# A change to a kernel

A Trainium2 kernel in raw Bass. Each change is traced through the code before it is run; then its result is given, and at the end why.

## The inputs

From the reference program:

~~~python
D_MODEL = 1024
BATCH = 1
SEQ = 1024
DEPTH = 1
DEC_BATCH = 1
DEC_SEQ = 32
PAST_LEN = 2048
CHUNK = 64
D_MIX = D_MODEL
D_MLSTM = D_MIX // 2
N_MLSTM_HEADS = 4
DH = D_MLSTM // N_MLSTM_HEADS
D_POOL = D_MIX - D_MLSTM
POOL_WINDOWS = (2, 4, 8, 16)
N_POOL_GROUPS = len(POOL_WINDOWS)
D_POOL_GROUP = D_POOL // N_POOL_GROUPS
POOL_STATE = max(POOL_WINDOWS) - 1
D_IN = 4 * D_MLSTM + 2 * N_MLSTM_HEADS + D_POOL
N_EXPERT_GROUPS = 4
EXPERTS_PER_GROUP = 4
N_EXPERTS = N_EXPERT_GROUPS * EXPERTS_PER_GROUP
TOP_K_INNER = 2
D_EXPERT = 512
EPS = 1e-6
M_INIT = -1e30
kernel_name = "hymba_mlstm_multipool_hiermoe_stream_step"
_drawn_inputs = setup_inputs
def setup_inputs(seed: int = 0) -> dict:
    key = jax.random.key(seed)
    ks = jax.random.split(key, 24)
    f32 = jnp.float32
    H = N_MLSTM_HEADS
    def nrm(k, shape, scale):
        return jax.random.normal(k, shape, f32) * scale
    b_gates = jnp.concatenate([nrm(ks[8], (DEPTH, H), 0.1),
                               jnp.linspace(3.0, 6.0, H, dtype=f32)[None, :] + nrm(ks[9], (DEPTH, H), 0.1)], axis=-1)
    return {
        'x_prompt': nrm(ks[0], (BATCH, SEQ, D_MODEL), 1.0),
        'x_sample': nrm(ks[1], (DEC_BATCH, DEC_SEQ, D_MODEL), 1.0),
        'state_mlstm_C': nrm(ks[2], (DEPTH, DEC_BATCH, H, DH, DH), 0.05),
        'state_mlstm_n': nrm(ks[3], (DEPTH, DEC_BATCH, H, DH), 0.05),
        'state_mlstm_m': nrm(ks[4], (DEPTH, DEC_BATCH, H), 1.0),
        'cache_pool': nrm(ks[5], (DEPTH, DEC_BATCH, POOL_STATE, D_POOL), 1.0),
        'norm1_g': 1.0 + nrm(ks[6], (DEPTH, D_MODEL), 0.02),
        'w_in': nrm(ks[7], (DEPTH, D_MODEL, D_IN), D_MODEL ** -0.5),
        'b_gates': b_gates,
        'mh_norm_g': 1.0 + nrm(ks[10], (DEPTH, D_MLSTM), 0.02),
        'pool_w': nrm(ks[11], (DEPTH, N_POOL_GROUPS, D_POOL_GROUP, D_POOL_GROUP), D_POOL_GROUP ** -0.5),
        'pool_scale': 1.0 + nrm(ks[12], (DEPTH, D_POOL), 0.1),
        'w_out': nrm(ks[13], (DEPTH, D_MIX, D_MODEL), D_MIX ** -0.5),
        'norm2_g': 1.0 + nrm(ks[14], (DEPTH, D_MODEL), 0.02),
        'w_router_group': nrm(ks[15], (DEPTH, D_MODEL, N_EXPERT_GROUPS), D_MODEL ** -0.5),
        'b_router_group': nrm(ks[16], (DEPTH, N_EXPERT_GROUPS), 0.01),
        'w_router_expert': nrm(ks[17], (DEPTH, D_MODEL, N_EXPERTS), D_MODEL ** -0.5),
        'b_router_expert': nrm(ks[18], (DEPTH, N_EXPERTS), 0.01),
        'w_gate': nrm(ks[19], (DEPTH, N_EXPERTS, D_MODEL, D_EXPERT), D_MODEL ** -0.5),
        'w_up': nrm(ks[20], (DEPTH, N_EXPERTS, D_MODEL, D_EXPERT), D_MODEL ** -0.5),
        'w_down': nrm(ks[21], (DEPTH, N_EXPERTS, D_EXPERT, D_MODEL), D_EXPERT ** -0.5),
        'norm_f_g': 1.0 + nrm(ks[22], (D_MODEL,), 0.02),
    }
def setup_inputs(seed=0):
    import zlib
    import numpy as np
    out = dict(_drawn_inputs(seed))
    spreads = {}
    factors = {'mh_norm_g': 3.517,
     'b_router_group': 5.02,
     'b_router_expert': 25.015,
     'norm_f_g': 8.017,
     'norm2_g': 3.296}
    for name, (base, spread) in spreads.items():
        noise = np.random.default_rng([zlib.crc32(name.encode()), seed]).standard_normal(out[name].shape)
        drawn = base * np.exp(spread * noise) if base else spread * noise
        out[name] = jnp.asarray(drawn.astype(out[name].dtype))
    for name, factor in factors.items():
        out[name] = (out[name] * factor).astype(out[name].dtype)
    return out
~~~

## The kernel

This version passes the check below. Parts that the changes do not touch are left out, as marked.

~~~python
import concourse.bass as bass
from concourse import mybir
from contextlib import ExitStack
def hymba_step(nc, x_prompt, x_sample, state_C, state_n, state_m, cache_pool, norm1_g, w_in, b_gates,
               mh_norm_g, pool_w, pool_scale, w_out, norm2_g, w_rg, b_rg, w_re, b_re,
               w_gate, w_up, w_down, norm_f_g,
               y_prompt, y_sample, C_prompt, n_prompt, m_prompt, pool_prompt,
               C_sample, n_sample, m_sample, pool_sample):
    F32, I32, U32 = mybir.dt.float32, mybir.dt.int32, mybir.dt.uint32
    ALU, ACT, AX = mybir.AluOpType, mybir.ActivationFunctionType, mybir.AxisListType
    P = 128
    D = x_prompt.shape[2]
    SEQ, DEC = x_prompt.shape[1], x_sample.shape[1]
    H, DH = state_C.shape[2], state_C.shape[3]
# ... lines 15 to 18 left out
    NE, FE = w_gate.shape[1], w_gate.shape[3]
# ... lines 20 to 27 left out
    DECP = 1
    TILE = [0, NT - 1] + list(range(1, NT - 1))
    ROWS = [DEC if t == DECP else P for t in range(NT)]
    START = [TILE[t] * P for t in range(NT)]
# ... lines 32 to 35 left out
    NP, RP, NQ = 5, 30, 4
    BLOCK = NP * RP
    PIECE = D // NQ
    MAXB = -(-TOK // BLOCK)
    CAP = MAXB * BLOCK
    SLOTS = ((BLOCK, 1), (BLOCK, 1), (P, 5), (136, 2), (140, 2))
    NS = sum(n for _, n in SLOTS)
    LR, FX = P, NE - 2
    SIZES = [n for n, count in SLOTS for _ in range(count)] + [BLOCK] * (FX - NS) + [LR] * 2
    SHORT = SIZES[:FX].count(P)
    def longer_than(j0):
        return sum(1 for n in SIZES[:j0 - 1] if n > P)
    NB = 2 * NE + 1
    assert NB >= NE + max((2 * TOK - m * min(SIZES)) // BLOCK + m for m in range(NE + 1))
    assert CAP >= min(SIZES) + -(-(TOK - min(SIZES)) // BLOCK) * BLOCK
    TABLE = -(-(NE * CAP + 32 * NP) // P) * P
    NR = EG + NE
    YB = (5, 6)
    YS = 7
    ZP = PIECE + 4
# ... lines 56 to 59 left out
    ids_d = nc.dram_tensor("ids_d", [TABLE, 2], F32).ap()
    h2_d = nc.dram_tensor("h2_d", [TOK + 1, D], F32).ap()
    ab_d = nc.dram_tensor("ab_d", [2, H, P], F32).ap()
    z_d = nc.dram_tensor("z_d", [TOK + 1, NQ * ZP], F32).ap()
    z_q = z_d.rearrange("t (q d) -> (t q) d", q=NQ)
    ctx = ExitStack()
    with ctx:
        def sb(name, shape, dt=F32):
            return ctx.enter_context(nc.sbuf_tensor(name, shape, dt))
        def sem(name):
            return ctx.enter_context(nc.semaphore(name))
# ... lines 71 to 76 left out
        xbuf = sb("xbuf", [P, 4, D])
# ... lines 78 to 141 left out
        fs = sb("fs", [P, 5, NT + 2])
# ... lines 143 to 158 left out
        tab = sA[0:1, :, :].rearrange("p h t -> p (h t)")[:, 0:(NB + 1 - FX) * NE].rearrange("p (j e) -> p j e", e=NE)
        cube = dexp[:, :, :].rearrange("p h t -> p (h t)").rearrange("p (a e f) -> p a e f", a=2, e=NE)
        kwf = kw[:, :, :].rearrange("p h d -> p (h d)")
        big = kwf[:, 0:NE * MAXB].rearrange("p (e k) -> p e k", e=NE)
        vec = kwf[:, 128:128 + 12 * NE].rearrange("p (a e) -> p a e", e=NE)
        tabf = kwf[0:1, 320:320 + 3 * (NB + 1)]
        picks = sig[:, 0, 0:NT * NE].rearrange("p (t e) -> p t e", t=NT)
        tabi = sb("tabi", [1, 2 * (NB + 1) + 3], I32)
        off = 2 * KD * FE + KF * D
        xg = wout[:, 0:2, :].rearrange("p a b -> p (a b)")[:, 0:NP * PIECE].rearrange("p (a d) -> p a d", a=NP)
        xgT = wout[:, 2:4, :].rearrange("p a b -> p (a b)")[:, 0:KD * NP * 32].rearrange(
            "p (k i a) -> p k i a", k=KD, a=NP)
        xgN = wout[:, 2:4, :].rearrange("p a b -> p (a b)")[:, 0:KD * NP * 32].rearrange("p (k n) -> p k n", k=KD)
        hid = win[:, off:off + KF * BLOCK].rearrange("p (k n) -> p k n", k=KF)
        off += KF * BLOCK
        sgl = win[:, off:off + 2 * BLOCK].rearrange("p (k n) -> p k n", k=2)
        off += 2 * BLOCK
        xgS = win[:, off:off + KD * NP * 32].rearrange("p (k a i) -> p k a i", k=KD, a=NP)
        assert off + KD * NP * 32 <= 15 * D
        PICKED = (LAST - 1, LAST)
        xp = [win[:, (15 + i) * D:(16 + i) * D].rearrange("p (k f) -> p k f", k=KD) for i in range(2)]
        xg1 = win[:, 17 * D:17 * D + NP * PIECE].rearrange("p (a d) -> p a d", a=NP)
        pick = [win[:, 19 * D + i * BLOCK:19 * D + (i + 1) * BLOCK].rearrange("p (a i) -> p a i", a=NP) for i in range(2)]
        PICKB = ((2, 0, 3), (3, 3, 6), (0, 6, 8))
        room = wout[:, 4:6, :].rearrange("p a b -> p (a b)")
        Z = room[:, 0:(NQ + 1) * ZP].rearrange("p (q d) -> p q d", q=NQ + 1)
        ZN = xbuf[:, :, :].rearrange("p a d -> p (a d)")[:, 0:(NQ + 1) * ZP].rearrange("p (q d) -> p q d", q=NQ + 1)
# ... lines 186 to 191 stand in the diff
        tok = few[:, 0:4].rearrange("p (a n) -> p a n", n=2)
        ug, gi, u, gap, out_of_range, us, ub = (few[:, 4 + 2 * n:6 + 2 * n] for n in range(7))
        gi = gi.bitcast(I32)
        zi = few[:, 18:20].bitcast(I32)
        osi = few[:, 20:24].bitcast(I32)
        own = few[:, 24:28].bitcast(I32)
        ss4 = few[0:32, 28:32]
        tokn = few[:, 32:36].rearrange("p (a n) -> p a n", n=2)
        seen = Z[:, 0:NQ + 1:NQ, PIECE]
        body = ZN[:, 0:NQ, 0:PIECE]
        B = [ctx.enter_context(nc.psum_tensor(f"bank{i}", [P, 512], F32)) for i in range(8)]
        def bank(i, rows, a, b):
            return B[i][0:rows, 0:a * b].rearrange("p (a b) -> p a b", a=a)
        x_in = [sem(f"x_in{i}") for i in range(4)]
        names = ["win_v", "win_o", "win_q", "win_k", "win_gu", "wout_in", "g1_in", "ident_ready", "small_in", "late_in", "ids_zeroed", "h2_filled",
                 "consts", "pool_step", "act_step", "dve_step",
                 "rs0", "xn_ready", "xT_done", "hT_ready", "v_done", "v_ready", "o_done", "eo_ready",
                 "sig_ready", "q_done", "q_ready", "k_done", "k_ready", "g_read", "gz_ready",
                 "gexp", "gu1", "gln", "gl_ready", "gT_done", "gT_read", "scan_ready", "hexp",
                 "hmT_done", "hmt_ready", "dec4_ready", "dec_done", "dcy_ready", "ab_out", "ab_in", "d_ready", "st_done",
                 "p_ready", "pt_ready", "kt_done", "kw_ready", "num_done", "upd_done", "nsb_ready",
                 "state_ready", "hv_ready", "hs0", "hm_ready", "hmt2_done", "mixa_ready", "u_done",
                 "u_ready", "dlt_ready", "pm_done", "mixb_ready", "out0_done", "out_done", "x1_ready", "rs20",
                 "xn2_ready", "x1_stored", "h2_stored", "h2T_done", "h2T_ready", "lo_done", "lgT_ready", "lg_done",
                 "lo_read", "rexp_in", "rexp", "route_ready", "rank_done", "rank_read", "slot_ready",
                 "scat0", "scat1", "hist_done", "hist_ready", "ul_ready", "ulT_done", "ul_out", "nT_done", "nT_out",
                 "stores", "table_ready"]
        S = {n: sem(n) for n in names}
        gathered = sem("gathered")
        first = [sem(f"first{c}") for c in range(NP)]
        tok_in, gi_ready, base_in, idx_ready = sem("tok_in"), sem("gi_ready"), sem("base_in"), sem("idx_ready")
# ... lines 223 to 229 stand in the diff
        ids_in, idt_ready = sem("ids_in"), sem("idt_ready")
        xt_raw, gx_ready = sem("xt_raw"), sem("gx_ready")
        gu_half, gu_done = sem("gu_half"), sem("gu_done")
        silu_ready, hid_ready, d0_used = sem("silu_ready"), sem("hid_ready"), sem("d0_used")
        dn_done = sem("dn_done")
        def hT_of(t, k):
            return hT[:, k, P:PAIR] if t == DECP else hT[:, k, 0:P]
        def m_before(t):
            return m0p[:, :] if t == 0 else m0s[:, :] if t == DECP else mfin[:, (TILE[t] - 1) % 2:(TILE[t] - 1) % 2 + 1]
        def m_after(t):
            c = 2 if t == DECP else TILE[t] % 2
            return mfin[:, c:c + 1]
        PAIRED = ((4, 0), (6, 1), (2, 5))
        def pair_of(which, t, n):
            b3, b1 = PAIRED[which]
            c0, c1 = (P, PAIR) if t == DECP else (0, P)
            return (B[b3][:, 0:3 * PAIR].rearrange("p (a b) -> p a b", a=3)[:, :, c0:c1] if n == 0
                    else B[b1][:, 0:PAIR].rearrange("p (a b) -> p a b", a=1)[:, :, c0:c1])
        def turn_a(t):
            return 2 + t % 2
        def turn_b(t):
            return 3 - t % 2
        def out_bank(t, n):
            return turn_b(t) if t == DECP else (turn_b(t), turn_a(t))[n] if t == 0 else (turn_a(t), turn_b(t))[n]
# ... lines 254 to 258 left out
        def after(eng, name, count):
            eng.wait_ge(S[name], count)
# ... lines 261 to 263 left out
        def _(sp):
            def load_x(t):
                src = x_prompt[0, START[t]:START[t] + P, :] if t != DECP else x_sample[0, :, :]
                sp.dma_start(xbuf[0:ROWS[t], t % 4, :], src).then_inc(x_in[t % 4], 16)
# ... lines 268 to 274 left out
            def small(dst, src):
                sp.dma_start(dst, src, allow_slow_non_contiguous=True).then_inc(S["small_in"], 16)
# ... lines 277 to 283 left out
            def late(dst, src):
                sp.dma_start(dst, src, allow_slow_non_contiguous=True).then_inc(S["late_in"], 16)
# ... lines 286 to 298 left out
            sp.dma_start(z_d[TOK, D:NQ * ZP].rearrange("(p n) -> p n", n=D // P), wr[0:2, 0, NR:NR + D // P]).then_inc(S["ids_zeroed"], 16)
            load_x(3)
            def load_gate_up(e, half):
                for n, (dst, src) in enumerate(((wg, w_gate), (wu, w_up))):
                    sp.dma_start(dst[:, half * KH:(half + 1) * KH, :],
                                 src[0, bass.ds(e, 1), :, :].rearrange(
# ... lines 305 to 320 left out
            for t in range(NT):
# ... lines 322 to 331 left out
                sp.dma_start(z_d[START[t]:START[t] + R, :].rearrange("p (q d) -> p q d", q=NQ)[:, :, 0:PIECE],
                             xbuf[0:R, t % 4, :].rearrange("p (q d) -> p q d", q=NQ)).then_inc(S["x1_stored"], 16)
# ... lines 334 to 350 left out
            sp.dma_start(nfg, norm_f_g.rearrange("(a d) -> a d", a=1).broadcast_to([P, D])).then_inc(nf_in, 16)
            sp.dma_start(nfq, norm_f_g.rearrange("(q d) -> q d", q=NQ).unsqueeze(1).broadcast_to([NQ, 32, PIECE])).then_inc(nf_in, 16)
            after(sp, "table_ready", 1)
            nblocks = sp.value_load(tabi[0:1, 2 * (NB + 1):2 * (NB + 1) + 1], min_val=NE, max_val=NB)
            sooner = sp.value_load(tabi[0:1, 2 * (NB + 1) + 1:2 * (NB + 1) + 2], min_val=NE - 3, max_val=NB - 3)
            with sp.Fori(3, nblocks + 1) as j:
                e = sp.value_load(tabi[0:1, bass.ds(j - 1, 1)], min_val=0, max_val=NE - 1)
# ... lines 358 to 365 left out
        def _(pool):
# ... lines 367 to 373 left out
            g.affine_select(out=ident[:, :], in_=ident[:, :], compare_op=ALU.not_equal, fill=1.0,
                                 base=0, pattern=[[-1, P]], channel_multiplier=1).then_inc(S["ident_ready"], 1)
# ... lines 376 to 379 left out
            link(g.affine_select(out=ustrict[:, :], in_=ones[:, :], compare_op=ALU.is_gt, fill=0.0,
                                 base=0, pattern=[[1, P]], channel_multiplier=-1))
            link(g.memset(wr[:, :, NR:32], 0.0))
            link(g.memset(stk[:, :], 0.0))
            for q in range(4):
                link(g.affine_select(out=stk[:, :], in_=stk[:, :], compare_op=ALU.not_equal, fill=1.0,
                                     base=-32 * q, pattern=[[-1, NR]], channel_multiplier=1))
# ... lines 387 to 393 left out
            link(g.iota(ioi[:, :], pattern=[[1, 64]], base=0, channel_multiplier=0))
            link(g.iota(tokid[:, :], pattern=[[NQ * P, NT]], base=0, channel_multiplier=NQ))
# ... lines 396 to 398 left out
            link(g.iota(tokid[:, 0:1], pattern=[[0, 1]], base=0, channel_multiplier=1))
            link(g.tensor_copy(fs[:, 3, 0:1], tokid[:, 0:1]))
            link(g.tensor_scalar(fs[:, 4, 0:1], qf[:, :], 32.0, None, ALU.mult))
            link(g.tensor_tensor(fs[:, 3, 0:1], fs[:, 3, 0:1], fs[:, 4, 0:1], ALU.subtract))
            for c, r in enumerate(RS):
                link(g.memset(past[:, c, 0:1], 0.0))
                link(g.tensor_scalar(past[:, c, 1:2], fs[:, 3, 0:1], float(r), 4 * FAR, ALU.is_ge, ALU.mult))
# ... lines 406 to 436 left out
            def causal(t):
                R = ROWS[t]
                after(pool, "p_ready", t + 1)
                g.affine_select(out=dexp[0:R, :, 0:R], in_=dexp[0:R, :, 0:R], compare_op=ALU.is_ge, fill=0.0,
                                base=0, pattern=[[0, H], [1, R]], channel_multiplier=-1).then_inc(S["pt_ready"], 1)
            def scatter(t):
                R = ROWS[t]
                after(pool, "slot_ready", t + 1)
                for n, name in enumerate(("scat0", "scat1")):
                    g.indirect_dma_start(out=ids_d, out_offset=bass.IndirectOffsetOnAxis(
                        ap=slots[0:R, n, t:t + 1].bitcast(U32), axis=0),
                        in_=ent[0:R, n, t, :], in_offset=None).then_inc(S[name], 16)
# ... lines 449 to 451 left out
            def gather_tokens(to, dst=xg, pieces=range(NP)):
                for c in pieces:
                    g.indirect_dma_start(out=dst[:, c, :], out_offset=None, in_=h2_q,
                                         in_offset=bass.IndirectOffsetOnAxis(ap=idt[:, c:c + 1].bitcast(U32), axis=0)
                                         ).then_inc(to[c], 16)
            def load_ids(row):
                src = ids_d[bass.ds(row, 32 * NP), :].rearrange("(i a) n -> i (a n)", a=NP)
                pool.dma_start(idraw.rearrange("p a n -> p (a n)"), src.unsqueeze(0).broadcast_to([NQ, 32, 2 * NP])
# ... lines 460 to 488 left out
            def stand(c):
                c = side[0] + (c or 9)
                g.tensor_tensor(pad[:, c:c + 1], pad[:, 0:1], pad[:, 0:1], ALU.mult)
            def fetch_block(j, pieces=range(NP)):
                pool.wait_ge(ids_in, 16 * j)
                pool.wait_ge(xt_raw, NP + j - 2)
                stand(4)
                add_quarter()
                pool.wait_ge(idt_ready, j)
                stand(1)
                gather_tokens([gathered] * NP, xg, pieces)
            def fetch_base(j):
                pool.wait_ge(gi_ready, j)
                stand(2)
                g.indirect_dma_start(out=Z[:, 0:NQ, :].rearrange("p q d -> p (q d)"), out_offset=None, in_=z_d,
                                     in_offset=bass.IndirectOffsetOnAxis(ap=gi[:, 0:1].bitcast(U32), axis=0)).then_inc(base_in, 16)
                g.indirect_dma_start(out=Z[:, NQ, :], out_offset=None, in_=z_q,
                                     in_offset=bass.IndirectOffsetOnAxis(ap=gi[:, 1:2].bitcast(U32), axis=0)).then_inc(base_in, 16)
            def keep_sums(j, n):
                pool.wait_ge(y_read, j + 1)
                stand(3)
                pool.wait_ge(idx_ready, j)
                stand(6)
                g.indirect_dma_start(out=z_d, out_offset=bass.IndirectOffsetOnAxis(ap=zi[:, 0:1].bitcast(U32), axis=0),
                                     in_=ZN[:, 0:NQ, :].rearrange("p q d -> p (q d)"), in_offset=None,
                                     bounds_check=TOK - 1, oob_is_err=False).then_inc(z_main, 16)
                if n > P:
                    g.indirect_dma_start(out=z_q, out_offset=bass.IndirectOffsetOnAxis(ap=zi[:, 1:2].bitcast(U32), axis=0),
                                         in_=ZN[:, NQ, :], in_offset=None,
                                         bounds_check=NQ * TOK - 1, oob_is_err=False).then_inc(z_over, 16)
            def sums_kept(j, n, longer):
                pool.wait_ge(z_main, 16 * j)
# ... lines 521 to 529 stand in the diff
                stand(8)
# ... lines 531 to 543 stand in the diff
            load_ids(CAP)
            fetch_block(2)
            after(pool, "x1_stored", 16 * NT)
            pool.wait_ge(seen_zeroed, 16)
            fetch_base(1)
            after(pool, "table_ready", 1)
            nblocks = pool.value_load(tabi[0:1, 2 * (NB + 1):2 * (NB + 1) + 1], min_val=NE, max_val=NB)
            sooner = pool.value_load(tabi[0:1, 2 * (NB + 1) + 1:2 * (NB + 1) + 2], min_val=NE - 3, max_val=NB - 3)
            spare = pool.value_load(tabi[0:1, 2 * (NB + 1) + 2:2 * (NB + 1) + 3], min_val=NE - 4 - SHORT, max_val=NB - 4 - SHORT)
            def row_of(j):
                return pool.value_load(tabi[0:1, bass.ds(j + NB, 1)], min_val=0, max_val=NE * CAP)
            load_ids(row_of(3))
            fetch_block(3)
            def turn(j, n, n_last, longer, more=True):
                if more:
                    load_ids(row_of(j + 3))
                if n_last:
                    store_rows(j - 1, n_last, longer - (n_last > P))
                keep_sums(j, n)
                if more:
                    fetch_block(j + 3, range(3))
                sums_kept(j, n, longer)
                fetch_base(j + 1)
                if more:
                    gather_tokens([gathered] * NP, xg, range(3, NP))
            turn(1, SLOTS[0][0], 0, 0)
            j0 = 2
            for n, count in SLOTS[1:]:
                turn(j0, n, SIZES[j0 - 2], longer_than(j0))
                if count > 1:
                    with pool.Fori(j0 + 1, j0 + count) as j:
                        turn(j, n, n, longer_than(j0) if n == P else j - (j0 - longer_than(j0)))
                j0 += count
            with pool.Fori(NS + 1, sooner + 1) as j:
                turn(j, BLOCK, BLOCK, j - 1 - SHORT)
            side[0] = 10
            turn(spare + SHORT + 2, BLOCK, BLOCK, spare + 1, False)
            side[0] = 0
            turn(sooner + 2, LR, BLOCK, spare + 2, False)
            side[0] = 10
            store_rows(sooner + 2, LR, spare + 2)
# ... lines 585 to 591 stand in the diff
        @block.scalar
        def _(act):
            step = [0]
            def link(ins):
                step[0] += 1
                ins.then_inc(S["act_step"], 1)
                act.wait_ge(S["act_step"], step[0])
            a = nc.scalar
            def rsqrt_start(src, rows, c, n, scale, done):
                link(a.activation(sm[0:rows, c:c + n], src, ACT.Ln, bias=epst[0:rows, :], scale=scale))
                a.activation(sm[0:rows, c + n:c + 2 * n], sm[0:rows, c:c + n], ACT.Exp, scale=-0.5).then_inc(S[done], 1)
            def norm_in(t):
                R = ROWS[t]
                act.wait_ge(x_in[t % 4], 16 * (t // 4 + 1))
                after(act, "xn_ready", t)
                after(act, "xT_done", t)
                link(a.activation(xn[0:R, :], xbuf[0:R, t % 4, :], ACT.Square, accum_out=sm[0:R, 0:1]))
                rsqrt_start(sm[0:R, 0:1], R, 1, 1, 1.0 / D, "rs0")
            def v_out(t):
                R, b = ROWS[t], t % 2
                after(act, "v_done", t + 1)
                if t == DECP:
                    for h in range(H):
                        last = a.activation(vaug[0:R, b, h, 0:DH], B[turn_a(t)][R * h:R * h + R, 0:DH], ACT.Copy)
# ... lines 616 to 694 left out
            def norm_2(t):
# ... lines 696 to 699 left out
                link(a.activation(xn2[0:R, :], xbuf[0:R, t % 4, :], ACT.Square, accum_out=sm[0:R, 8:9]))
                rsqrt_start(sm[0:R, 8:9], R, 9, 1, 1.0 / D, "rs20")
            def picked_rows(t):
                a.activation(xp[t - PICKED[0]], xbuf[:, t % 4, :].rearrange("p (f k) -> p k f", k=KD), ACT.Copy
# ... lines 704 to 709 left out
            for i in range(NT + 2):
# ... lines 711 to 745 left out
                if i == 3:
                    act.dma_start(z_q[0:NQ * TOK, PIECE:ZP].rearrange("(p n) d -> p n d", p=P),
                                  wr[:, 0, NR:NR + ZP - PIECE].unsqueeze(1).broadcast_to([P, NQ * TOK // P, ZP - PIECE])).then_inc(seen_zeroed, 16)
# ... lines 749 to 767 left out
            def silus(j, n):
                for f in range(KF):
                    act.wait_ge(gu_done, 4 * j + (f + 1))
                    act.wait_ge(hid_ready, 4 * j + max(f - 1, 0))
                    a.activation(sgl[:, f % 2, 0:n], B[GB[f]][:, 0:n], ACT.Silu).then_inc(silu_ready, 1)
            def row_of(j):
                return act.value_load(tabi[0:1, bass.ds(j + NB, 1)], min_val=0, max_val=NE * CAP)
            def load_tokens(row):
                act.dma_start(tokn[:, 0, :], ids_d[bass.ds(row, P), :]).then_inc(tok_in, 16)
                act.dma_start(tokn[:, 1, :], ids_d[bass.ds(row + P, 32), :].unsqueeze(0).broadcast_to([NQ, 32, 2])).then_inc(tok_in, 16)
            def finish(j, n):
                act.preload_act_table_set("natural_log_exp_and_others")
                act.wait_ge(y_read, j + 1)
                last = a.activation(scrap[:, 0:D].rearrange("p (q d) -> p q d", q=NQ), body, ACT.Square, accum_out=fs[:, 0, 0:1])
                if n > P:
                    for q in range(NQ):
                        last = a.activation(scrap4[0:32, q * PIECE:(q + 1) * PIECE], ZN[32 * q:32 * q + 32, NQ, 0:PIECE], ACT.Square,
                                            accum_out=ss4[:, q:q + 1])
                    last.then_inc(squared, 1)
                    act.wait_ge(squared, 2 * j - 1)
                    a.activation(scrap[0:32, D:D + NQ], ss4, ACT.Copy, accum_out=fs[0:32, 0, 1:2]).then_inc(squared, 1)
                else:
                    last.then_inc(squared, 2)
                act.wait_ge(squared, 2 * j)
                w = 2 if n > P else 1
                a.activation(fs[:, 1, 0:w], fs[:, 0, 0:w], ACT.Ln, bias=epst[:, :], scale=1.0 / D).then_inc(logged, 1)
                act.wait_ge(logged, j)
# ... lines 795 to 813 stand in the diff
            with act.Fori(NS + 1, sooner + 2) as j:
                block_of(j, BLOCK)
            block_of(sooner + 2, LR)
            block_of(sooner + 3, LR, False)
        @block.vector
        def _(dve):
            step = [0]
            def link(ins):
                step[0] += 1
                ins.then_inc(S["dve_step"], 1)
                dve.wait_ge(S["dve_step"], step[0])
            v = nc.vector
            def wide(x, shape):
                return x.unsqueeze(2).broadcast_to(shape)
            def newton(rows, ss, y0, c, n, scale):
                t1, t2 = sm[0:rows, c:c + n], sm[0:rows, c + n:c + 2 * n]
                link(v.tensor_scalar(t1, ss, scale, EPS, ALU.mult, ALU.add))
                link(v.tensor_tensor(t2, y0, y0, ALU.mult))
                link(v.tensor_tensor(t2, t2, t1, ALU.mult))
                link(v.tensor_scalar(t2, t2, -0.5, 1.5, ALU.mult, ALU.add))
                link(v.tensor_tensor(t1, t2, y0, ALU.mult))
                return t1
            def norm_x(t):
                R = ROWS[t]
# ... lines 838 to 840 left out
                v.tensor_scalar(xn[0:R, :], xbuf[0:R, t % 4, :], r, None, ALU.mult).then_inc(S["xn_ready"], 1)
# ... lines 842 to 903 left out
            def routing(t):
# ... lines 905 to 912 left out
                link(v.tensor_reduce(out=ahead, in_=ge, axis=AX.X, op=ALU.add))
                link(v.tensor_reduce(out=lost, in_=ge.rearrange("p g a b -> p g b a"), axis=AX.X, op=ALU.add))
# ... lines 915 to 931 left out
            def gaps(t):
                R = ROWS[t]
                diff = rt[0:R, 64:64 + NE]
                link(v.tensor_reduce(out=rt[0:R, 56:57], in_=rt[0:R, 0:EG], axis=AX.X, op=ALU.max))
# ... lines 936 to 938 left out
                v.tensor_reduce(out=rt[0:R, 29:30], in_=diff, axis=AX.X, op=ALU.add).then_inc(S["rexp_in"], 1)
# ... lines 940 to 960 left out
            def first_rows():
                dve.wait_ge(base_scaled, 1)
                after(dve, "out_done", NT)
                for n, (b, k0, k1) in enumerate(PICKB):
                    dve.wait_ge(picked, n + 1)
                    for k in range(k0, k1):
                        at = B[b][:, (k - k0) * BLOCK:(k - k0 + 1) * BLOCK].rearrange("p (a i) -> p a i", a=NP)
                        v.scalar_tensor_tensor(out=xgT[:, k, 0:RP, :].rearrange("p i a -> p a i"), in0=at, scalar=g2m[:, k:k + 1], in1=xgS[:, k, :, 0:RP],
# ... lines 969 to 980 left out
            def seats(t):
# ... lines 982 to 984 left out
                for n in range(2):
                    link(v.tensor_tensor(rt[0:R, 96 + 16 * n:112 + 16 * n], oh[0:R, t, n, :], place, ALU.mult))
                    link(v.tensor_reduce(out=slotf[0:R, n, t:t + 1], in_=rt[0:R, 96 + 16 * n:112 + 16 * n], axis=AX.X, op=ALU.add))
# ... lines 988 to 1000 left out
            def new_state(t):
                st = Cs if t == DECP else Cp
                for h in range(H):
                    src = B[6][:, 2 * V1:3 * V1] if h == 3 else bank(1, P, 3, V1)[:, h]
                    last = v.scalar_tensor_tensor(out=st[:, h, :], in0=st[:, h, :], scalar=dcy[:, h:h + 1], in1=src,
# ... lines 1006 to 1079 left out
            def residual(t):
                R = ROWS[t]
                for n, name in enumerate(("out0_done", "out_done")):
                    b = out_bank(t, n)
                    if t == DECP:
                        after(dve, "out_done", t + 1)
                        for h in range(H):
                            at = xbuf[0:R, t % 4, 512 * n + DH * h:512 * n + DH * h + DH]
                            last = v.tensor_tensor(at, B[b][R * h:R * h + R, DH * n:DH * n + DH], at, ALU.add)
# ... lines 1089 to 1091 left out
                    v.tensor_tensor(xbuf[0:R, t % 4, 512 * n:512 * n + 512], B[b][0:R, :],
                                    xbuf[0:R, t % 4, 512 * n:512 * n + 512], ALU.add).then_inc(S["x1_ready"], 1)
# ... lines 1094 to 1100 left out
            def scale_x1(t):
                R, r = ROWS[t], sm[0:ROWS[t], 11:12]
                after(dve, "h2_stored", 16 * t)
                v.tensor_scalar(xn2[0:R, :], xbuf[0:R, t % 4, :], r, None, ALU.mult).then_inc(S["xn2_ready"], 1)
# ... lines 1105 to 1107 left out
            v.memset(fs[:, 0, :], 1.0)
# ... lines 1109 to 1118 left out
            for n, count in SLOTS + ((BLOCK, FX - NS), (LR, 2)):
                v.memset(szv[:, p0:p0 + count], float(n))
                p0 += count
# ... lines 1122 to 1217 left out
            NJ = NB + 1
            dve.wait_ge(S["rank_read"], NT)
            key, pos, size, base, over, ext, xin, xpos, thr, row1, row2, val = (vec[:, c, :] for c in range(12))
# ... lines 1221 to 1226 left out
            link(v.tensor_reduce(out=pos, in_=cube[:, 0], axis=AX.X, op=ALU.add))
            link(v.tensor_tensor(cube[:, 0], across(order[:, :]), wide(pos, [P, NE, NE]), ALU.is_equal))
            link(v.tensor_tensor(cube[:, 1], cube[:, 0], across(szv[:, :]), ALU.mult))
            link(v.tensor_reduce(out=size, in_=cube[:, 1], axis=AX.X, op=ALU.add))
# ... lines 1231 to 1233 left out
            link(v.tensor_reduce(out=ext, in_=big, axis=AX.X, op=ALU.add))
# ... lines 1235 to 1243 left out
            link(v.tensor_reduce(out=ej[:, 0:NE], in_=cube[0:1, 1].rearrange("p e f -> p f e"), axis=AX.X, op=ALU.add))
            link(v.tensor_tensor(tab[:, :, :], all_j(xin), wide(jx, row), ALU.is_le))
            link(v.tensor_copy(ends, ej[:, FX:NE]))
            link(v.tensor_reduce(out=ex, in_=tab[:, :, :], axis=AX.X, op=ALU.add))
# ... lines 1248 to 1253 left out
            link(v.tensor_reduce(out=bx, in_=tab[:, :, :], axis=AX.X, op=ALU.add))
# ... lines 1255 to 1264 left out
            link(v.tensor_copy(tabi[:, 0:NJ], ej))
            link(v.tensor_copy(tabi[:, NJ:2 * NJ], rj))
# ... lines 1267 to 1269 left out
            v.tensor_copy(tabi[:, 2 * NJ:2 * NJ + 3], rt[0:1, 0:3]).then_inc(S["table_ready"], 1)
# ... lines 1271 to 1288 left out
            def chained(ins, j, n, by=1):
                ins.then_inc(row_step, by)
                dve.wait_ge(row_step, STEPS * (j - 1) + n)
            def units_of(j):
                dve.wait_ge(tok_in, 32 * j)
                chained(v.tensor_tensor(ub, tokn[:, :, 0], units[:, 0, :], ALU.mult), j, 1)
                dve.wait_ge(y_read, j)
                v.tensor_copy(tok, tokn)
                v.tensor_tensor(ug, ub, units[:, 1, :], ALU.add)
                v.tensor_tensor(gi, ub, units[:, 1, :], ALU.add).then_inc(gi_ready, 1)
            def places_of(j, n):
                v_past = past[:, RS.index(n - P) if n > P else 0, :]
                dve.wait_ge(gi_ready, j)
                opening = isinstance(j, int) and j == 1
                chained(v.tensor_tensor(u, ug, v_past, ALU.add), j, 7, 6 if opening else 1)
                v.tensor_scalar(ub, u, FAR, None, ALU.add)
                chained(v.tensor_tensor(gap, u, units[:, 2, :], ALU.subtract), j, 8)
                chained(v.tensor_scalar(out_of_range, gap, 0.0, FAR, ALU.is_lt, ALU.mult), j, 9)
                chained(v.scalar_tensor_tensor(out=us, in0=gap, scalar=FAR, in1=out_of_range, op0=ALU.add, op1=ALU.add), j, STEPS)
                dve.wait_ge(base_in, 32 * j)
                if not opening:
                    dve.wait_ge(took, j - 1)
                v.scalar_tensor_tensor(out=zi, in0=seen, scalar=FAR, in1=u, op0=ALU.mult, op1=ALU.add)
                v.scalar_tensor_tensor(out=osi[:, 0:2], in0=seen, scalar=-FAR, in1=ub, op0=ALU.mult, op1=ALU.add)
                v.scalar_tensor_tensor(out=osi[:, 2:4], in0=seen, scalar=-FAR, in1=us, op0=ALU.mult, op1=ALU.add).then_inc(idx_ready, 1)
                dve.wait_ge(idx_ready, j)
                v.tensor_scalar(ZN[:, :, PIECE], Z[:, :, PIECE], 1.0, None, ALU.add)
            def sums(j, n):
                if n > P:
                    dve.wait_ge(dn_done, 2 * j + 1)
                    v.scalar_tensor_tensor(out=ZN[:, NQ, 0:PIECE], in0=B[YS][:, 0:PIECE], scalar=tok[:, 1, 1:2],
                                           in1=Z[:, NQ, 0:PIECE], op0=ALU.mult, op1=ALU.add)
                for c, b in enumerate(YB):
                    dve.wait_ge(dn_done, 2 * j + c + 1)
                    half = Z[:, 2 * c:2 * c + 2, 0:PIECE]
# ... lines 1324 to 1332 stand in the diff
                chained(v.tensor_tensor(t2, t2, t1, ALU.mult), base, n0 + 1)
                chained(v.tensor_scalar(t2, t2, -0.5, 1.5, ALU.mult, ALU.add), base, n0 + 2)
                if n > P:
                    chained(v.tensor_tensor(t1, t2, y0, ALU.mult), base, n0 + 3)
                    for q in range(1, NQ):
                        last = v.tensor_copy(fs[32 * q:32 * q + 32, 3, 1:2], fs[0:32, 3, 1:2])
# ... lines 1339 to 1344 stand in the diff
                                              in1=nfg.rearrange("p (q d) -> p q d", q=NQ), op0=ALU.mult, op1=ALU.mult)
                if n > P:
                    if not (isinstance(j, int) and j == 1):
                        dve.wait_ge(out_over, 32 * longer)
                    last = v.scalar_tensor_tensor(out=yo, in0=ZN[:, NQ, 0:PIECE], scalar=fs[:, 3, 1:2], in1=nfq,
                                                  op0=ALU.mult, op1=ALU.mult)
                last.then_inc(out_ready, 1)
            def block_of(j, n, n_last, longer, more=True):
                if more:
                    gather_turn(j)
                products(j, n)
                if more:
                    gather_scale(j)
                rows_out(j - 1, n_last, longer - (n_last > P) if n_last > P else None, j, 2)
                places_of(j, n)
                sums(j, n)
                if more:
                    units_of(j + 1)
            v.memset(fs[:, 0, 0:2], 1.0).then_inc(y_read, 1)
            dve.sem_inc(hid_ready, 4)
            units_of(1)
# ... lines 1366 to 1374 stand in the diff
            spare = dve.value_load(tabi[0:1, 2 * (NB + 1) + 2:2 * (NB + 1) + 3], min_val=NE - 4 - SHORT, max_val=NB - 4 - SHORT)
            j0 = 2
            for n, count in SLOTS[1:]:
                block_of(j0, n, SIZES[j0 - 2], longer_than(j0))
                if count > 1:
                    with dve.Fori(j0 + 1, j0 + count) as j:
                        block_of(j, n, n, longer_than(j0) if n == P else j - (j0 - longer_than(j0)))
                j0 += count
            with dve.Fori(NS + 1, sooner + 2) as j:
# ... lines 1384 to 1390 stand in the diff
                return nc.tensor.matmul(out, lhsT, rhs, start=first, stop=last)
            def transposed(b, src, rows, name, n=4, sems=S):
                for k in range(n):
                    ins = nc.tensor.transpose(bank(b, P, n, rows)[:, k], src[:, k * P:(k + 1) * P], ident[0:rows, 0:rows])
                if name:
                    ins.then_inc(S[name], 1)
            def x_transposes(t):
                R = ROWS[t]
                after(pe, "xn_ready", t + 1)
                if t == 2:
                    after(pe, "q_ready", 2)
                    after(pe, "k_ready", 2)
                elif t >= 1:
                    after(pe, "dcy_ready", t - 1)
                    after(pe, "mixb_ready", t - 1)
                transposed(0, xn[0:R, 0:512], R, None)
                if t > 2:
                    after(pe, "state_ready", t - 1)
                transposed(1, xn[0:R, 512:1024], R, "xT_done")
            def h2_transposes(t):
                R = ROWS[t]
                after(pe, "x1_ready", 2 * t + (1 if t == LAST else 2))
                after(pe, "hT_ready", min(t + 3, NT))
                if t != LAST - 1:
                    after(pe, "mixb_ready", t + 1)
                    after(pe, "state_ready", t + 1)
                transposed(h2_bank(t, 0), xbuf[0:R, t % 4, 0:512], R, "h2T_done")
                after(pe, "x1_ready", 2 * t + 2)
                transposed(h2_bank(t, 1), xbuf[0:R, t % 4, 512:1024], R, "h2T_done")
# ... lines 1420 to 1590 left out
            def first_picks(t):
# ... lines 1592 to 1594 left out
                for b, k0, k1 in PICKB:
                    for k in range(k0, k1):
                        at = B[b][:, (k - k0) * BLOCK:(k - k0 + 1) * BLOCK].rearrange("p (a i) -> p a i", a=NP)
                        last = mm(at, xp[i][:, k, :], pick[i], i == 0 and k == k0, i == 1 and k == k1 - 1)
# ... lines 1599 to 1728 left out
            for n in range(PIECE // P):
# ... lines 1730 to 1746 left out
            def expert(j, N):
                gate_up(j, N)
                pe.wait_ge(y_read, j)
                for half in range(2):
# ... lines 1751 to 1753 left out
                    if N > P:
                        for k in ks:
                            for q in range(NQ):
                                mm(B[YS][32 * q:32 * q + N - P, 0:PIECE], hid[:, k, P:N], wd[:, k, q * PIECE:(q + 1) * PIECE],
# ... lines 1758 to 1766 left out
            j0 = 1
            for n, count in SLOTS:
                with nc.Fori(j0, j0 + count, engines=PE_ONLY, head_slot=HEAD) as j:
                    expert(j, n)
                j0 += count
            after(pe, "table_ready", 1)
            sooner = pe.value_load(tabi[0:1, 2 * (NB + 1) + 1:2 * (NB + 1) + 2], min_val=NE - 3, max_val=NB - 3)
            with nc.Fori(NS + 1, sooner + 2, engines=PE_ONLY, head_slot=HEAD) as j:
                expert(j, BLOCK)
            expert(sooner + 2, LR)
            expert(sooner + 3, LR)
# ... lines 1778 to 1802 left out
~~~

## The check

Each version is built for the chip and then run in the instruction-level simulator with its race detector on. The run must end, and the outputs must be finite and agree with the reference within bounds. A version can fail by a data race, a semaphore race, a deadlock, NaN or inf, wrong values, a read of memory that it has not written, or a refusal by the build. The simulator fills memory that was never written with NaN and refuses most reads of bytes that still belong to an earlier tile. The race detector takes semaphore waits and drains, with what follows from them, as order. Queue order serves between TensorE's matmuls and transposes, except in the row-tile case below; on another engine it does not order a compute instruction's write after an earlier compute instruction's read, whatever the distance. It also counts as data races, when nothing orders them, two engines on one PSUM bank and 32-partition quadrant, reads included; two matmuls from different row tiles of one tiling mode into one bank and quadrant; and two Pool instructions in which different Q7 cores both read or both write the same 16 partitions, the cores being counted from each operand's start partition. A wait on an engine's compute instruction covers its earlier compute instructions. Most reads of SBUF or PSUM bytes last written under another tensor's name are refused, padding included.

## Change 1, to the kernel above

~~~diff
--- before.py
+++ after.py
@@ -186,6 +186,7 @@
         nfq = room[:, (NQ + 1) * ZP:(NQ + 1) * ZP + PIECE]
         yo = room[:, (NQ + 1) * ZP + PIECE:(NQ + 1) * ZP + 2 * PIECE]
         nfg, yt = wout[:, 6, :], wout[:, 7, :]
+        yl = xbuf[:, 2, :]
         scrap = hT[:, :, :].rearrange("p k t -> p (k t)")
         scrap4 = h2T[:, :, :].rearrange("p k t -> p (k t)")
         few = mixT[:, :, :].rearrange("p k t -> p (k t)")
@@ -223,7 +224,7 @@
         took, y_read, z_main, z_over = sem("took"), sem("y_read"), sem("z_main"), sem("z_over")
         squared, summed, fs0, out_ready = sem("squared"), sem("summed"), sem("fs0"), sem("out_ready")
         out_main, out_over, seen_zeroed, nf_in = sem("out_main"), sem("out_over"), sem("seen_zeroed"), sem("nf_in")
-        row_step, logged = sem("row_step"), sem("logged")
+        row_step, logged, yl_ready = sem("row_step"), sem("logged"), sem("yl_ready")
         xp_ready, pick_ready, picked = sem("xp_ready"), sem("pick_ready"), sem("picked")
         turned, base_scaled = sem("turned"), sem("base_scaled")
         w_loaded = [sem(f"w_loaded{c}") for c in range(6)]
@@ -521,9 +522,7 @@
                 if n > P:
                     pool.wait_ge(z_over, 16 * (longer + 1))
             def store_rows(j, n, longer):
-                pool.wait_ge(out_ready, j)
                 if not (isinstance(j, int) and j == 1):
-                    stand(5)
                     pool.wait_ge(out_over, 32 * longer)
                     stand(7)
                     pool.wait_ge(out_main, 32 * (j - 1))
@@ -531,13 +530,17 @@
                 g.tensor_copy(own, osi).then_inc(took, 1)
                 pool.wait_ge(took, j)
                 stand(0)
+                pool.wait_ge(out_ready, j)
+                stand(5)
+                send_rows(yt, own, n)
+            def send_rows(src, at, n):
                 for c, (dst, rows) in enumerate(((y_prompt[0], SEQ), (y_sample[0], DEC))):
                     g.indirect_dma_start(out=dst, out_offset=bass.IndirectOffsetOnAxis(
-                        ap=own[:, 2 * c:2 * c + 1].bitcast(U32), axis=0), in_=yt, in_offset=None,
+                        ap=at[:, 2 * c:2 * c + 1].bitcast(U32), axis=0), in_=src, in_offset=None,
                         bounds_check=rows - 1, oob_is_err=False).then_inc(out_main, 16)
                     if n > P:
                         g.indirect_dma_start(out=dst.rearrange("t (q d) -> (t q) d", q=NQ), out_offset=bass.IndirectOffsetOnAxis(
-                            ap=own[:, 2 * c + 1:2 * c + 2].bitcast(U32), axis=0), in_=yo, in_offset=None,
+                            ap=at[:, 2 * c + 1:2 * c + 2].bitcast(U32), axis=0), in_=yo, in_offset=None,
                             bounds_check=NQ * rows - 1, oob_is_err=False).then_inc(out_over, 16)
             after(pool, "h2_stored", 16 * NT)
             after(pool, "out_done", NT)
@@ -585,7 +588,9 @@
             side[0] = 0
             pool.wait_ge(idx_ready, nblocks)
             stand(6)
-            store_rows(sooner + 3, LR, spare + 2)
+            pool.wait_ge(out_ready, nblocks)
+            stand(8)
+            send_rows(yl, osi, LR)
             pool.wait_ge(out_over, 32 * (spare + 2))
             stand(4)
             pool.wait_ge(out_main, 32 * (sooner + 3))
@@ -795,19 +800,22 @@
                 a.activation(fs[:, 2, 0:w], fs[:, 1, 0:w], ACT.Exp, scale=-0.5).then_inc(fs0, 1)
                 act.preload_act_table_set("silu_and_others")
             def block_of(j, n, more=True):
-                silus(j, n)
                 if more:
                     act.wait_ge(gi_ready, j)
                     load_tokens(row_of(j + 1))
+                silus(j, n)
                 finish(j, n)
             after(act, "scat0", 16 * NT)
             after(act, "scat1", 16 * NT)
             load_tokens(0)
+            silus(1, SLOTS[0][0])
             after(act, "table_ready", 1)
-            nblocks = act.value_load(tabi[0:1, 2 * (NB + 1):2 * (NB + 1) + 1], min_val=NE, max_val=NB)
             sooner = act.value_load(tabi[0:1, 2 * (NB + 1) + 1:2 * (NB + 1) + 2], min_val=NE - 3, max_val=NB - 3)
-            j0 = 1
-            for n, count in SLOTS:
+            act.wait_ge(gi_ready, 1)
+            load_tokens(row_of(2))
+            finish(1, SLOTS[0][0])
+            j0 = 2
+            for n, count in SLOTS[1:]:
                 with act.Fori(j0, j0 + count) as j:
                     block_of(j, n)
                 j0 += count
@@ -1324,9 +1332,11 @@
                     last = v.scalar_tensor_tensor(out=ZN[:, 2 * c:2 * c + 2, 0:PIECE], in0=B[b][:, :].rearrange("p (q d) -> p q d", q=2), scalar=tok[:, 0, 1:2],
                                                   in1=half, op0=ALU.mult, op1=ALU.add)
                 last.then_inc(y_read, 1)
-            def rows_out(j, n, longer, base, n0, by=1):
+            def root_of(j, n, base, n0, by=1):
                 w = 2 if n > P else 1
                 dve.wait_ge(fs0, j)
+                if isinstance(j, int) and j == 1:
+                    dve.wait_ge(nf_in, 32)
                 y0, t1, t2 = fs[:, 2, 0:w], fs[:, 3, 0:w], fs[:, 4, 0:w]
                 v.tensor_scalar(t1, fs[:, 0, 0:w], 1.0 / D, EPS, ALU.mult, ALU.add)
                 chained(v.tensor_tensor(t2, y0, y0, ALU.mult), base, n0, by)
@@ -1339,6 +1349,8 @@
                     chained(last, base, n0 + 4)
                 else:
                     chained(v.tensor_tensor(t1, t2, y0, ALU.mult), base, n0 + 4, 2)
+            def rows_out(j, n, longer, base, n0, by=1):
+                root_of(j, n, base, n0, by)
                 if not (isinstance(j, int) and j == 1):
                     dve.wait_ge(out_main, 32 * (j - 1))
                 last = v.scalar_tensor_tensor(out=yt.rearrange("p (q d) -> p q d", q=NQ), in0=body, scalar=fs[:, 3, 0:1],
@@ -1366,9 +1378,8 @@
             products(1, SLOTS[0][0])
             gather_turn(1)
             gather_scale(1)
-            dve.wait_ge(nf_in, 32)
-            v.memset(ZN[:, :, PIECE:ZP], 0.0)
             places_of(1, SLOTS[0][0])
+            v.memset(ZN[:, :, PIECE + 1:ZP], 0.0)
             sums(1, SLOTS[0][0])
             units_of(2)
             sooner = dve.value_load(tabi[0:1, 2 * (NB + 1) + 1:2 * (NB + 1) + 2], min_val=NE - 3, max_val=NB - 3)
@@ -1384,7 +1395,12 @@
                 block_of(j, BLOCK, BLOCK, j - 1 - SHORT)
             block_of(sooner + 2, LR, BLOCK, spare + 2)
             block_of(sooner + 3, LR, LR, spare + 2, False)
-            rows_out(sooner + 3, LR, None, sooner + 4, 1)
+            dve.wait_ge(y_read, sooner + 4)
+            v.tensor_tensor(yl.rearrange("p (q d) -> p q d", q=NQ), body, nfg.rearrange("p (q d) -> p q d", q=NQ), ALU.mult
+                            ).then_inc(yl_ready, 1)
+            root_of(sooner + 3, LR, sooner + 4, 1)
+            dve.wait_ge(yl_ready, 1)
+            v.tensor_scalar(yl, yl, fs[:, 3, 0:1], None, ALU.mult).then_inc(out_ready, 1)
         @block.tensor
         def _(pe):
             def mm(out, lhsT, rhs, first=True, last=True):
~~~

### Trace

1. The hunks in order.
- Adds `yl = xbuf[:, 2, :]`.
- Adds semaphore `yl_ready`.
- `store_rows` drops the leading `out_ready` wait and `stand(5)`.
- Both return after the `own` copy; the DMAs move to `send_rows(src, at, n)`.
- The last Pool store becomes `send_rows(yl, osi, LR)` after waits on `idx_ready` and `out_ready`.
- ACT: tokens load before `silus`; block 1 is peeled with `silus(1)` ahead of `table_ready`; `nblocks` goes.
- DVE: `rows_out` is split into `root_of` plus the product, and the `nf_in` wait moves into `root_of(1)`.
- The ZN memset shrinks to `PIECE + 1:ZP` and follows `places_of(1)`.
- The last block computes `yl` in two operations.

2. Space of `yl`. D = 1024, PIECE = 256, ZP = 260. ZN takes (4+1)·260 = 1300 floats of xbuf, 0..1299. `yl` takes 2048..3071, so the two are disjoint. It is SBUF, fp32, [128, 1024], under the name xbuf, legal for DVE and for a DMA source. `yl` is fully written by the tensor_tensor before any read.

3. Who else still holds xbuf slot 2? The x1 store DMAs read it. Pool waits `x1_stored` 16·NT before `fetch_base(1)`, and DVE waits `base_in` 32 in `places_of(1)`, so DVE is behind them. PE transposes of that slot precede the `dn_done` increments that DVE waits for. ACT's Square in `norm_2` precedes ACT's later `fs0` increments. No later printed line names the slot.

4. `store_rows(j)` now reads `osi` before `out_ready` j. Is `osi` of block j complete? It runs in turn j+1, and turn j contained `keep_sums(j)` with `pool.wait_ge(idx_ready, j)`. `idx_ready` is incremented by the last osi write and covers the earlier half. Trip j=1: turn(1) waits `idx_ready` 1, turn(2) copies. Middle j=6: same. Final `store_rows(sooner + 2)`: `keep_sums(sooner + 2)` came just before. Can block j+1 overwrite `osi` first? `dve.wait_ge(took, j - 1)` in `places_of(j+1)` needs `took` j. That holds.

5. Is `own` overwritten under earlier DMAs? For j>1 the `out_over` and `out_main` 32·(j-1) waits still precede the copy. For j=1 nothing earlier reads `own`; its bytes are mixT, and Pool waited `out_done` NT.

6. Cycle through `took`? Copy j now needs outputs of j-1 and `idx_ready` j, and no longer `out_ready` j. DVE reaches `out_ready` j in block j+1 before it waits `took` j. Pool's `out_ready` j wait comes before `keep_sums(j+1)`, which DVE's `rows_out(j)` does not need; that waits `fs0` j and `out_main` 32·(j-1), sent in Pool's previous turn. No cycle.

7. `stand` columns of `pad`. From one `took` wait to the next a turn writes 9, 5, 3, 6, 4, 1, 2, then 7, 8; all differ, as before with 5 moved. At the end: after the wait on `took` sooner+2 come 19, 15, then 6, 8, 4. Column 8 was last written in `store_rows(sooner + 1)` and column 6 in `keep_sums(sooner + 2)`; both are covered by that wait. The line `stand(8)` at 530 remains inside `store_rows`.

8. Last send. `sooner` is bounded by NE-3..NB-3 beside nblocks NE..NB, so nblocks = sooner+3. `out_ready` gets one increment per block through sooner+2, then one from the final tensor_scalar: sooner+3. Pool's wait fits. `osi` is read by the DMA itself; idx_ready = nblocks was waited, and no `places_of` follows. `took` sooner+3 is never produced, and DVE's highest wait on it is sooner+2.

9. `out_main` with two sends in flight: does an intermediate wait mix increments? The send of sooner+3 goes out without waiting 32·(sooner+2). The only later wait is 32·(sooner+3), the whole total. DVE's last wait, 32·(sooner+1), precedes the `out_ready` that lets send sooner+2 start. `out_over` gets nothing from either, as LR = 128 is not above P. The Trainium skill's DMA page warns that two DMAs sharing a semaphore can fill each other's counts; here only the full sum is awaited.

10. Do those two sends write the same DRAM rows? `osi` is in range only when `seen` marks the second visit, so each token has one writing block; other indices exceed the bound and are skipped. Their sources, `yt` and `yl`, are distinct.

11. ACT `load_tokens(row_of(j + 1))` before `silus(j)`: can it overwrite `tokn`? `gi_ready` j follows every DVE read of tokn in `units_of(j)`. `tok_in` 32·(j+1) is met only by the new pair. Could the wait lock? `units_of(j)` ends DVE block j-1 and needs sums j-1, fed by PE work on j-1, whose silus are done. Nothing there needs silus(j). Fine for j=2, 7 and sooner+2.

12. `silus(1)` before `table_ready`: f=2 and f=3 wait `hid_ready` 5 and 6, from DVE `products(1)`. DVE passes `table_ready` on its own, then `units_of(1)` needs `tok_in` 32, issued before silus. PE experts for the slots precede its own table wait. The sgl bytes belong to win, read by PE for projections before `gu_done` 5. Slot 1 has count 1, so loops from 2 over `SLOTS[1:]` match. `row_of(2)` and `sooner` are read after the table wait. No printed ACT line still needs `nblocks`.

13. The removed `nf_in` wait. The first read of nfg is the yt product in `rows_out(1)`, called as int 1 from block_of(2); `root_of` waits 32 there. nfq likewise. Did it protect ZN? Now `places_of(1)` waits `base_in` 32 before its first write into ZN, which carries x1_stored. ACT's picked copy of slot 0 is ordered by `picked` in `first_rows`.

14. Memset columns 257..259 against the counter column 256 and the sums 0..255: disjoint. `keep_sums(1)` waits `y_read` 2, incremented after the memset on DVE, so the full 260 columns are written and visible to the DMA.

15. Final DVE counts. y_read starts at 1, so after block sooner+3 it is sooner+4, as waited. Body and nfg are only read, beside ACT's Square. `root_of(sooner+3, LR, sooner+4, 1)` chains steps 1, 2, 3, then 5 with an increment of 2, as the old call did. t1 is finished by that wait, and `yl_ready` 1 orders the in-place scaling. (z·g)·r differs from (z·r)·g only in rounding.

16. Riskiest accesses are the early `osi` copy, closed by `idx_ready` j in `keep_sums`, and the late use of xbuf slot 2, closed by `x1_stored` through `base_in`. No fault was found; the residual doubt is unprinted lines around `products` and Pool's setup. The forecast is a pass.

Verdict before the run: it passes the check (chance of passing: 84 in 100).

### Result

The version passed the check. It also gave the right result on a Trainium2 chip.

## Why change 1 passed

A near version failed with a data race:

~~~text
RaceCondition: Single-core race (core 0)
READ(xbuf) without proper synchronization with prior op WRITE(xbuf) which is DVE instruction #1396, but this READ is only synchronized with DVE instructions through #1394.
[cut]
~~~

From that version to this one:

~~~diff
--- before.py
+++ after.py
@@ -1396,4 +1396,5 @@
             block_of(sooner + 2, LR, BLOCK, spare + 2)
             block_of(sooner + 3, LR, LR, spare + 2, False)
+            dve.wait_ge(y_read, sooner + 4)
             v.tensor_tensor(yl.rearrange("p (q d) -> p q d", q=NQ), body, nfg.rearrange("p (q d) -> p q d", q=NQ), ALU.mult
                             ).then_inc(yl_ready, 1)
~~~

The weakest place is the final block's new product. It reads `body`, a view of `ZN` and so of `xbuf`, directly after `sums` wrote those bytes on the same engine. The old tail, `rows_out(sooner + 3, ...)`, read `body` only after `dve.wait_ge(fs0, j)`. ACT raises `fs0` in `finish`, behind `act.wait_ge(y_read, j + 1)`, so that wait also covered the sums. The change puts the product ahead of `root_of`, where the `fs0` wait now lives, and so leaves that cover behind.

`dve.wait_ge(y_read, sooner + 4)` replaces it. `y_read` starts at 1 from the memset and gains 1 per block: 1 + (sooner + 3) = sooner + 4. The increment sits on the last sums instruction, and the wait covers the earlier ones.

The near version lacks only this line. Its message is a read of `xbuf` after DVE write #1396, with order only through #1394. As the versions differ only in the wait before it, the read is the `yl` product; #1396 is likely one of the two sums writes.

The rule comes from the check's terms and the message. The Trainium skill's VectorE page agrees: the DRAIN does not make a same-engine read-after-write safe. The later in-place scaling is ordered by `dve.wait_ge(yl_ready, 1)`. This version ran correctly on a chip; the near version on a chip is not run.

The trace in hindsight. The forecast was right. Step 15 decided it, with "after block sooner+3 it is sooner+4, as waited", but it counted the wait without saying that moving the product ahead of the `fs0` wait made it necessary. Step 16 is false in "Riskiest accesses are the early `osi` copy": the near version's race is on `xbuf`, the read of `body` after the sums. The recounted numbers agree: `hid_ready` 5 and 6, chain steps 1, 2, 3, 5, and `out_ready` sooner+3. Step 12 leans on the left-out `products`, and step 13 on the left-out value of `LAST`. The pass settles the doubt about unprinted lines for the check.

To carry over. When a product is moved ahead of a wait on another engine's result, check whether that wait also ordered the product's read after the same Vector engine's own earlier write, and find the semaphore wait or explicit drain that now does so.
